# A change to a kernel

A Trainium2 kernel in raw Bass. Each change is traced through the code before it is run; then its result is given, and at the end why.

## The inputs

From the reference program:

~~~python
D_MODEL = 1024
BATCH = 1
SEQ = 256
DEPTH = 1
CHUNK = 64
MEM_LEN = 256
CONV_DIM = D_MODEL
CONV_WIDTH = 3
SB_HEADS = 16
SB_HEAD_DIM = 64
SB_DIM = SB_HEADS * SB_HEAD_DIM
SB_BLOCK = 128
X_HEADS = 4
X_HEAD_DIM = 256
X_DIM = X_HEADS * X_HEAD_DIM
N_BRANCH = 3
D_FF = 4 * D_MODEL
EPS = 1e-6
IN_SPLITS = [CONV_DIM, CONV_DIM, CONV_DIM, SB_DIM, SB_DIM, SB_DIM, X_DIM, N_BRANCH * D_MODEL]
IN_COLS = int(sum(IN_SPLITS))
DEPTH_2 = 2
FOX_HEADS = 8
FOX_HEAD_DIM = 64
FOX_WIDTH = FOX_HEADS * FOX_HEAD_DIM
RET_HEADS = 4
RET_HEAD_DIM = 128
RET_WIDTH = RET_HEADS * RET_HEAD_DIM
MIX_WIDTH = FOX_WIDTH + RET_WIDTH
IN_COLS_2 = 3 * FOX_WIDTH + FOX_HEADS + 4 * RET_WIDTH
D_FF_2 = 4 * D_MODEL
Q_BLOCK = 128
RET_CHUNK = 128
ROPE_BASE = 10000.0
LN_EPS = 1e-5
GN_EPS = 1e-5
DEEPNORM_ALPHA = (2 * DEPTH_2) ** 0.25
DEEPNORM_BETA = (8 * DEPTH_2) ** -0.25
_drawn_inputs = setup_inputs
def setup_inputs(seed=0):
    out = dict(first_inputs(seed))
    for name, value in second_inputs(seed + 1).items():
        if name != "x":
            out[name + "_2"] = value
    return out
def setup_inputs(seed=0):
    import zlib
    import numpy as np
    out = dict(_drawn_inputs(seed))
    spreads = {}
    factors = {'g_mix': 2.689,
     'g_mem': 8.0,
     'q_norm_g': 8.0,
     'k_norm_g': 8.0,
     'g_mlp': 3.034,
     'ret_gn_g_2': 8.0}
    for name, (base, spread) in spreads.items():
        noise = np.random.default_rng([zlib.crc32(name.encode()), seed]).standard_normal(out[name].shape)
        drawn = base * np.exp(spread * noise) if base else spread * noise
        out[name] = __import__('jax').numpy.asarray(drawn.astype(out[name].dtype))
    for name, factor in factors.items():
        out[name] = (out[name] * factor).astype(out[name].dtype)
    return out
~~~

## The kernel

This version passes the check below. Parts that the changes do not touch are left out, as marked.

~~~python
import numpy as np
import concourse.bass as bass
from concourse import mybir
from contextlib import ExitStack
F32 = mybir.dt.float32
F32R = mybir.dt.float32r
ALU = mybir.AluOpType
ACT = mybir.ActivationFunctionType
AX = mybir.AxisListType
P = 128
D = 1024
T = 256
KT = D // P
FF = 4 * D
HALF = KT * 256
LAYERS = 2
EPS_RMS, EPS_LN, EPS_GN = 1e-6, 1e-5, 1e-5
ALPHA = (2 * LAYERS) ** 0.25
# ... lines 19 to 26 left out
LFV, LFQ, LFK, LRQ, LFQ2, LFK2, LRK, LRG, LRV, LWO, LFFN = 0, 2, 3, 4, 6, 7, 8, 10, 12, 14, 18
HALVES2 = 50
EVACS1, EVACS2 = 60, 12
FOX_HEADS, RET_HEADS = 8, 4
# ... lines 31 to 37 left out
class Steps:
    def __init__(self, eng, sem, base=0):
        self.eng, self.sem, self.base, self.n = eng, sem, base, 0
    def mark(self, ins):
        ins.then_inc(self.sem, 1)
# ... lines 43 to 49 stand in the diff
        def sem(name):
            return ctx.enter_context(nc.semaphore(name))
        raw = sb("raw", [P, 2, HALF])
        w_hi = sb("w_hi", [P, 4, HALF], F32R)
        w_lo = sb("w_lo", [P, 4, HALF], F32R)
        H_hi, H_lo = sb("H_hi", [P, KT, T], F32R), sb("H_lo", [P, KT, T], F32R)
        R_hi, R_lo = sb("R_hi", [P, KT, T], F32R), sb("R_lo", [P, KT, T], F32R)
# ... lines 57 to 59 left out
        B5, B6, B7 = (sb(f"B{i}", [P, KT, T]) for i in (5, 6, 7))
# ... lines 61 to 63 left out
        sqh = sb("sqh", [P, 2, 512])
        rs = sb("rs", [P, 3, T])
# ... lines 66 to 70 left out
        ident, gt = cst[:, C_ID:C_ID + P], cst[:, C_GT:C_GT + P]
# ... lines 72 to 74 left out
        one_col = cst[:, C_ONE:C_ONE + 1]
# ... lines 76 to 78 left out
        kx, qx = B6, B7
# ... lines 80 to 85 left out
        g_mlp = B6[:, 0:4, :].rearrange("p a t -> p (a t)")
# ... lines 87 to 90 left out
        stats = rs[:, 0, 0:64].rearrange("p (m n) -> p m n", m=2)
        hid_s = spb[:, :, :, :].rearrange("p a b t -> p (a b t)")[:, 0:1024].rearrange(
            "p (a n) -> p a n", a=2)
        fq, fk = B1[:, 0:4, :], B1[:, 4:8, :]
# ... lines 95 to 102 left out
        rg, ro = (B6[:, 4 * i:4 * i + 4, :].rearrange("p a t -> p (a t)").rearrange("p (m n) -> p m n", m=2)
                  for i in range(2))
        gn_row = B1[:, 0:2, :].rearrange("p a t -> p (a t)")
        gn_stats = rs[:, 0, 64:192].rearrange("p (m n) -> p m n", m=2)
        rsig = sqh
        con = B7[:, :, :].rearrange("p a t -> p (a t)")[:, 0:CONSTS2]
        cos_b = con[:, C_COS:C_COS + 128].rearrange("p (m j) -> p m j", m=2)
        sin_b = con[:, C_SIN:C_SIN + 256].rearrange("p (m d j) -> p m d j", m=2, d=2)
        decay = con[:, C_DECAY:C_DECAY + 4 * T].rearrange("p (h n) -> p h n", h=4)
# ... lines 112 to 121 stand in the diff
        aps = ctx.enter_context(nc.psum_tensor("aps", [P, 4, 512], F32))
        raw_loaded = [sem("raw_loaded0"), sem("raw_loaded1")]
        names = """in_loaded0 in_loaded1 mem_loaded x_loaded par_loaded con_loaded lpar_loaded out_stored
            hi_ready lo_ready gemm_done evac act_step dve_step pads
            nsq nsum nvar nlog nrow nt nhi nlo resid acc_ready sqsum rows_loaded gn_row_loaded
            t_sq t_var t_log t_z t_tr
            up_tr
            staged_free conv_y cv_hi cv_lo
            sb_z sb_sp sb_soft sb_lb sb_t sb_arg sb_e sb_a sb_o sb_ohi sb_olo
            hsq hn_sum hn_var hn_log hn_row hn_norm
# ... lines 132 to 138 stand in the diff
        def acc(m, cp):
            return aps[:, 2 * m + cp, :]
        def wo_acc(m, cp):
            return gps[:, ((1, 2), (3, 0))[m][cp], :]
        def chunk(buf, m, j):
            return buf[:, m, 512 * j:512 * (j + 1)]
        def turned(m, j):
            return aps[:, 2 * m + j, :]
# ... lines 147 to 158 left out
        def retention_bank(h):
            return (aps[:, 0, :], aps[:, 1, :], gps[:, 1, :], gps[:, 3, :])[h]
        def retention_out(b):
            return (aps[:, 1, :], aps[:, 0, :])[b]
        def retention_turned(m):
            return aps[:, 2 + m, :]
        def rotated(u):
            return aps[:, u % 2, :]
# ... lines 167 to 171 left out
        def _(sp):
# ... lines 173 to 180 left out
            sp.dma_start(par[:, :], par1).then_inc(s["par_loaded"], 16)
            sp.dma_start(cst[:, :], con1).then_inc(s["par_loaded"], 16)
# ... lines 183 to 186 left out
            sp.dma_start(B7[:, :, :], mem_t.rearrange("(k p) t -> p k t", p=P)).then_inc(s["mem_loaded"], 16)
            sp.dma_start(lpar[:, :], par2[0]).then_inc(s["lpar_loaded"], 16)
            with sp.Fori(0, 17) as i:
                for a in range(2):
                    sp.wait_ge(s["lo_ready"], i * 2 + a + 3)
                    sp.dma_start(raw[:, a, :], w1[i * 2 + a + 4]).then_inc(raw_loaded[a], 16)
            sp.wait_ge(s["sb_z"], SB_PAIRS)
            sp.dma_start(X, x.rearrange("(m p) d -> p m d", p=P)).then_inc(s["x_loaded"], 16)
            def load_main(first, last):
                with sp.Fori(first, last) as i:
                    for a in range(2):
                        sp.wait_ge(s["lo_ready"], i * 2 + a + 37)
                        sp.dma_start(raw[:, a, :], w1[i * 2 + a + 38]).then_inc(raw_loaded[a], 16)
            load_main(0, 6)
            sp.wait_ge(s["cx_s"], X_HEADS)
            sp.dma_start(g_mlp, rows1[0:1, :].to_broadcast([P, D])).then_inc(s["rows_loaded"], 16)
            sp.dma_start(con, con2).then_inc(s["con_loaded"], 16)
# ... lines 204 to 206 left out
            for ly in range(LAYERS):
# ... lines 208 to 217 left out
                sp.wait_ge(s["fx_l"], 4 * ly + 4)
                sp.dma_start(gn_row, rows3[ly:ly + 1, :].to_broadcast([P, 4 * P])).then_inc(s["gn_row_loaded"], 16)
# ... lines 220 to 225 left out
                if ly + 1 < LAYERS:
                    sp.dma_start(lpar[:, :], par2[ly + 1]).then_inc(s["lpar_loaded"], 16)
# ... lines 228 to 237 left out
            for m in range(2):
                for j in range(2):
                    sp.wait_ge(s["t_z"], 4 * (N_LN + 2 * LAYERS - 2) + 2 * m + j + 1)
# ... lines 241 to 244 left out
        def _(act):
            st = Steps(act, s["act_step"])
            def split(h0, l, start=False):
                act.wait_ge(raw_loaded[raw_slot(l)], raw_count(h0, l))
                if not start:
                    act.wait_ge(s["gemm_done"], h0 + (l - 3))
                act.activation(w_hi[:, ring(l), :], raw[:, raw_slot(l), :], ACT.Copy)\
                   .then_inc(s["hi_ready"], 1)
            def split_gates(n):
                act.wait_ge(s["lpar_loaded"], 16 * (n + 1))
                act.activation(wf_hi[:, :], lpar[:, W_F:PARAMS2], ACT.Copy).then_inc(s["wf_hi_ready"], 1)
            def bank(l, ringsize=3):
                return gps[:, l % ringsize, :]
            def two(ap):
                return ap.rearrange("p (a t) -> p a t", a=2)
            def evac(dst, src, done, scale=1.0):
                act.wait_ge(s["gemm_done"], done)
                act.activation(dst, src, ACT.Copy, scale=scale).then_inc(s["evac"], 1)
            def rsqrt_start(v, tmp, r0, done):
                st.mark(act.activation(tmp, v, ACT.Ln))
                st.settle()
                act.activation(r0, tmp, ACT.Exp, scale=-0.5).then_inc(done, 1)
            def squares(src, sq, q0, q1, done):
                act.activation(sq[:, 2 * q0:2 * q1, 0:T], src[:, 2 * q0:2 * q1, :], ACT.Square)\
                   .then_inc(done, 1)
# ... lines 270 to 300 left out
            def up(h, l, uu, par_, a, fresh=False):
                act.wait_ge(s["gemm_done"], h + (l + 1))
# ... lines 303 to 310 left out
            def up_relu(h0, l0, ub, m):
                act.wait_ge(s["gemm_done"], h0 + (l0 + m + 1))
# ... lines 313 to 315 left out
            def up_hi(n, ub, m):
                act.wait_ge(s["up_tr"], 2 * n + m + 1)
                act.activation(Q_hi[:, 0:4, m * P:(m + 1) * P], four(up_bank(0, m)), ACT.Copy)\
                   .then_inc(s["ffn_hi"], 1)
            def ffn(h0, l0, n):
# ... lines 321 to 338 left out
                        split(hf, l0 + 10 + a)
                    split(hf, l0 + 12)
                    split(hf, l0 + 13)
                for a in range(2):
                    up(h0, l0 + 26 + a, ub + (14 + a), 1, a)
# ... lines 344 to 352 stand in the diff
                act.wait_ge(s["sb_o"], i + 1)
                act.activation(Q_hi[:, i, :], gps[:, 3, 0:T], ACT.Copy).then_inc(s["sb_ohi"], 1)
            def sb_softplus(i):
                act.wait_ge(s["sb_z"], i + 1)
                if i >= 2:
                    act.wait_ge(s["sb_o"], i - 1)
                b = spb[:, i % 2, :, :]
                st.mark(act.activation(b, aps[:, 0:2, 0:384], ACT.Abs))
                st.settle()
                st.mark(act.activation(b, b, ACT.Exp, scale=-1.0))
                st.settle()
                act.activation(b, b, ACT.Ln, bias=one_col).then_inc(s["sb_sp"], 1)
# ... lines 365 to 368 left out
            def head_squares(n):
                i = n % 4
                act.wait_ge(s["evac"], (MK + n if n < 4 else XQ + n - 4) + 1)
                if n >= 2:
                    act.wait_ge(s["hn_sum"], n - 1)
                act.activation(two(sqh[:, n % 2, :]), (kx if n < 4 else qx)[:, 2 * i:2 * i + 2, :],
                               ACT.Square).then_inc(s["hsq"], 1)
            def head_rsqrt(n):
                act.wait_ge(s["hn_var"], n + 1)
                rsqrt_start(rs[:, 2, :], rs[:, 0, :], rs[:, 1, :], s["hn_log"])
            def cx_out(h):
                act.wait_ge(s["cx_o"], h + 1)
                act.activation(ox[:, 2 * h:2 * h + 2, :], two(aps[:, 2, :]), ACT.Copy)\
                   .then_inc(s["cx_oe"], 1)
            def cx_copy(h):
# ... lines 384 to 386 left out
                act.activation(xpt, aps[:, 3, :], ACT.Copy).then_inc(s["cx_pt"], 1)
            def cx_exp(h):
# ... lines 389 to 391 left out
                for t in range(2):
                    act.activation(xp[:, t, :], aps[:, h % 2, t * T:(t + 1) * T], ACT.Exp,
                                   bias=small[:, 1, 2 * h + t:2 * h + t + 1], scale=1.0 / 16,
# ... lines 395 to 404 left out
            for h in range(FFN1):
                ps = bank(h)
# ... lines 407 to 431 left out
                elif h < WO1:
                    if (h - 36) % 4 == 1:
                        for m in range(2):
                            act.wait_ge(s["gemm_done"], h + 1)
                            act.wait_ge(s["staged_free"], staged_n + m - 1)
                            act.activation(gate[:, m, :], bank(h - 1 + m), ACT.Sigmoid).then_inc(s["evac"], 1)
# ... lines 438 to 470 left out
                if XQ <= h < XQ + 4:
                    i = h - XQ
                    act.wait_ge(s["gemm_done"], XQ)
# ... lines 474 to 485 left out
                if h == GATED["x"] - 1:
                    act.wait_ge(s["gemm_done"], h + 1)
# ... lines 488 to 497 left out
            for ly in range(LAYERS):
# ... lines 499 to 501 left out
                def fox_softplus():
                    act.wait_ge(s["f_gate"], ly + 1)
                    st.mark(act.activation(gate_tmp, gate_rows, ACT.Abs))
                    st.settle()
                    st.mark(act.activation(gate_tmp, gate_tmp, ACT.Exp, scale=-1.0))
                    st.settle()
                    act.activation(gate_tmp, gate_tmp, ACT.Ln, bias=one_col[0:FOX_HEADS, :]).then_inc(s["f_sp"], 1)
                def fox_out(c):
                    act.wait_ge(s["fx_o"], ly * 4 + c + 1)
                    act.activation(Q_hi[:, c, :], gps[:, 3, 0:T], ACT.Copy).then_inc(s["fx_ohi"], 1)
                def fox_copy(c):
                    act.wait_ge(s["fx_t"], ly * 4 + c + 1)
                    act.activation(fpt, aps[:, 2:4, 0:384], ACT.Copy).then_inc(s["fx_pt"], 1)
                def fox_exp(c):
                    act.wait_ge(s["fx_max"], ly * 4 + c + 1)
                    for hh in range(2):
                        for t, (c0, c1) in enumerate(((0, 128), (128, 384))):
                            i = 4 * c + 2 * hh + t
                            act.activation(fl[:, hh, c0:c1], fl[:, hh, c0:c1], ACT.Exp,
                                           bias=small[:, 1, i:i + 1], accum_out=small[:, 2, i:i + 1])\
                               .then_inc(s["fx_e"], 1)
                act.preload_act_table_set("natural_log_exp_and_others")
                def rotated_out(r):
                    act.wait_ge(s["rt_tr"], ly * 4 + r + 1)
                    act.activation((rq if r < 2 else rk)[:, :, (r % 2) * P:(r % 2 + 1) * P],
                                   four(rotated(r)), ACT.Copy).then_inc(s["rt_c"], 1)
                for l in range(LWO):
                    ps = bank(l + 2)
                    done = h0 + (l + 1)
# ... lines 531 to 538 stand in the diff
                        for m in range(2):
                            evac(turning[:, (l - LRQ) // 2 + m, :], bank(l + 1 + m), done)
                    elif l == LRG + 1:
                        for m in range(2):
                            act.wait_ge(s["gemm_done"], done)
                            act.activation(rsig[:, m, :], bank(LRG + 2 + m), ACT.Sigmoid).then_inc(s["rg_sig"], 1)
                    elif l == LRV + 1:
                        for m in range(2):
                            evac(rv[:, m, :], bank(LRV + 2 + m), done)
                    if l == LFV + 1:
                        act.wait_ge(s["f_mm"], ly + 1)
# ... lines 550 to 560 stand in the diff
                        rotated_out((l - 7) // 2)
                        rotated_out((l - 7) // 2 + 1)
                    if l <= LRV:
                        split(g0, p + l + 4)
                    if 4 <= l <= 10 and l % 2 == 0:
# ... lines 566 to 569 left out
                for m in range(2):
                    gs = gn_stats[:, m, :]
                    act.wait_ge(s["gn_v"], ly * 2 + m + 1)
                    st.mark(act.activation(gs[:, 52:56], gs[:, 32:36], ACT.Ln))
                    st.settle()
                    act.activation(gs[:, 36:40], gs[:, 52:56], ACT.Exp, scale=-0.5).then_inc(s["gn_log"], 1)
                for m in range(2):
                    gs = gn_stats[:, m, :]
                    act.wait_ge(s["gn_r"], ly * 2 + m + 1)
                    for h in range(RET_HEADS):
                        c = slice(h * P, (h + 1) * P)
                        ins = act.activation(ro[:, m, c], retention_out(m)[:, c], ACT.Identity,
                                             scale=gs[:, 44 + h:45 + h], bias=gs[:, 48 + h:49 + h])
                    ins.then_inc(s["gn_n"], 1)
                split(g0, p + LFFN)
                for m in range(2):
                    act.wait_ge(s["gn_tr"], ly * 2 + m + 1)
                    act.activation(operand(Q_hi, m, 1), four(retention_turned(m)), ACT.Copy)\
# ... lines 588 to 596 left out
        def _(dve):
# ... lines 598 to 607 left out
            def two(ap):
                return ap.rearrange("p (a t) -> p a t", a=2)
            def rsqrt(ps, scale, eps, v, r0, a, r, ready, log, count, done, between=None):
                dve.tensor_scalar(v, ps, scale, eps, ALU.mult, ALU.add).then_inc(ready, 1)
# ... lines 612 to 616 left out
            def newton(v, r0, a, r, done):
# ... lines 618 to 625 left out
                else:
                    ins.then_inc(done, 1)
# ... lines 628 to 677 left out
            def sum_done(n, m, j, last):
                if m == 0:
                    dve.wait_ge(s["acc_ready"], 2 * n + j + 1)
                else:
                    dve.wait_ge(s["gemm_done"], last - 1 + j)
            def mlp_norm(last):
# ... lines 684 to 686 left out
                def rooted(m):
                    dve.wait_ge(s["t_sq"], 2 * m + 2)
                    st.settle()
                    dve.tensor_scalar(stats[:, m, 14:15], stats[:, m, 20:21], stats[:, m, 21:22],
                                      EPS_RMS, ALU.add, ALU.add).then_inc(s["t_var"], 1)
# ... lines 692 to 706 left out
            def layer_norm(n, out, hi, lo, last):
# ... lines 708 to 719 left out
                def finished(m, j):
                    t = chunk(X, m, j)
                    dve.scalar_tensor_tensor(t, t, stats[:, m, 17:18], b_row[:, 512 * j:512 * (j + 1)],
                                             ALU.mult, ALU.add).then_inc(s["t_z"], 1)
# ... lines 724 to 797 left out
            def mask_diagonals(b, done):
# ... lines 799 to 801 left out
                ins.then_inc(done, 1)
            def sb_out(i):
                dve.wait_ge(s["sb_ohi"], i + 1)
                dve.tensor_tensor(Q_lo[:, i, :], gps[:, 3, 0:T], Q_hi[:, i, :].bitcast(F32),
                                  ALU.subtract).then_inc(s["sb_olo"], 1)
            def sb_parts(i):
# ... lines 808 to 814 left out
                dve.scalar_tensor_tensor(b, z, 0.0, b, ALU.min, ALU.subtract).then_inc(s["sb_lb"], 1)
            def sb_arg(i):
# ... lines 817 to 819 left out
                dve.tensor_tensor(b, b, aps[:, 2:4, 0:384], ALU.subtract).then_inc(s["sb_arg"], 1)
# ... lines 821 to 838 left out
            def cx_max(h):
# ... lines 840 to 843 left out
                dve.tensor_scalar(small[:, 1, 2 * h:2 * h + 2], small[:, 0, 2 * h:2 * h + 2],
                                  -1.0 / 16, None, ALU.mult).then_inc(s["cx_max"], 1)
# ... lines 846 to 859 left out
            for h in range(FFN1):
# ... lines 861 to 870 left out
                if CH <= h < MK:
                    dve.wait_ge(s["evac"], h + 1)
# ... lines 873 to 875 left out
                    if h < CB:
                        t = u[:, 2 * i:2 * i + 2, 2:T + 2]
                        dve.wait_ge(s["pads"], 1)
                        dve.tensor_tensor(t, t, sg, ALU.mult).then_inc(s["staged_free"], 1)
# ... lines 880 to 890 left out
                    else:
                        t = y[:, 2 * i:2 * i + 2, :]
                        dve.tensor_tensor(t, t, sg, ALU.mult).then_inc(s["staged_free"], 1)
                elif 36 <= h < WO1 and (h - 36) % 4 == 3:
                    for m in range(2):
                        dve.wait_ge(s["evac"], h + m)
# ... lines 897 to 899 left out
                        if h < GATED["x"]:
                            dve.tensor_tensor(t, sg, gg, ALU.mult).then_inc(s["staged_free"], 1)
                        else:
                            st.mark(dve.tensor_tensor(sg, sg, gg, ALU.mult))
                            st.settle()
                            dve.tensor_tensor(t, t, sg, ALU.add).then_inc(s["staged_free"], 1)
# ... lines 906 to 936 left out
                if h == GATED["x"] - 1:
                    for i in range(4):
                        dve.wait_ge(s["ox_hi"], i + 1)
                        dve.tensor_tensor(Q_lo[:, 2 * i:2 * i + 2, :], ox[:, 2 * i:2 * i + 2, :],
                                          Q_hi[:, 2 * i:2 * i + 2, :].bitcast(F32), ALU.subtract)\
# ... lines 942 to 952 left out
            for a in range(2):
                split(HALVES1, LFQ + a)
            dve.wait_ge(s["con_loaded"], 16)
            for ly in range(LAYERS):
                h0 = ly * HALVES2 + HALVES1
                p = 2 * ly
                g0 = h0 - p
                e0 = ly * EVACS2 + EVACS1
                def fox_decays():
# ... lines 962 to 981 stand in the diff
                    dve.tensor_reduce(top[:, 0:3:2], fl[:, :, 0:128], AX.X, ALU.max)
                    st.mark(dve.tensor_reduce(top[:, 1:4:2], fl[:, :, 128:384], AX.X, ALU.max))
                    st.settle()
                    dve.tensor_scalar(small[:, 1, 4 * c:4 * c + 4], top, -1.0, None, ALU.mult)\
                       .then_inc(s["fx_max"], 1)
                def fox_scale(c):
                    dve.wait_ge(s["fx_e"], ly * 16 + 4 * c + 4)
                    r = small[:, 3, 4 * c:4 * c + 4]
                    st.mark(dve.reciprocal(r, small[:, 2, 4 * c:4 * c + 4]))
                    st.settle()
                    first, second = blocks(r)
                    dve.tensor_tensor(fl[:, :, 0:128], fl[:, :, 0:128], first.to_broadcast([P, 2, P]), ALU.mult)
                    dve.tensor_tensor(fl[:, :, 128:384], fl[:, :, 128:384], second.to_broadcast([P, 2, T]),
                                      ALU.mult).then_inc(s["fx_p"], 1)
                def fox_out(c):
                    dve.wait_ge(s["fx_ohi"], ly * 4 + (c + 1))
                    dve.tensor_tensor(Q_lo[:, c, :], gps[:, 3, 0:T], Q_hi[:, c, :].bitcast(F32),
                                      ALU.subtract).then_inc(s["fx_oe"], 1)
                def rotate(u):
                    x = turning[:, u, :].rearrange("p (h d j) -> p h d j", h=4, d=2)
                    dve.wait_ge(s["evac"], e0 + evac_count((LRQ if u < 2 else LRK) + u % 2))
                    if u:
                        dve.wait_ge(s["rt_x"], ly * 4 + u)
                    for d in range(2):
                        st.mark(dve.tensor_tensor(rott[:, :, d, :], x[:, :, 1 - d, :],
                                                  sin_b[:, u % 2, d, :].unsqueeze(1).to_broadcast([P, 4, 64]), ALU.mult))
                    st.settle()
                    st.mark(dve.tensor_tensor(x, x, cos_b[:, u % 2, :].unsqueeze(1).unsqueeze(1)
                                              .to_broadcast([P, 4, 2, 64]), ALU.mult))
                    st.settle()
                    dve.tensor_tensor(x, x, rott, ALU.add).then_inc(s["rt_x"], 1)
                def retention_mask(h):
                    sc = (aps[:, 0, :], aps[:, 1, :], gps[:, 1, :], gps[:, 3, :])[h]
                    dve.wait_ge(s["rn_s"], ly * 4 + h + 1)
                    dve.tensor_tensor(inner[:, h, 0:256], sc[:, 0:256], decay[:, h, :], ALU.mult)
                    ins = dve.tensor_tensor(inner[:, h, 256:384], sc[:, 256:384], decay[:, h, 0:128], ALU.mult)
                    if h % 2:
                        ins.then_inc(s["rn_m"], 1)
                def gated(m):
                    dve.wait_ge(s["rg_sig"], ly * 2 + m + 1)
                    dve.tensor_tensor(rg[:, m, :], gps[:, (LRG + 2 + m) % 3, :], rsig[:, m, :], ALU.mult)\
                       .then_inc(s["rg_t"], 1)
                def scaled_gate(m):
                    dve.wait_ge(s["rg_t"], ly * 2 + m + 1)
                    st.mark(dve.tensor_tensor(rg[:, m, :], rg[:, m, :], gn_row, ALU.mult))
# ... lines 1027 to 1034 stand in the diff
                        fox_max((l - 4) // 2)
                    if l == 12:
                        for h in range(RET_HEADS):
                            retention_mask(h)
                    if l <= LRV:
                        split(g0, p + l + 4)
# ... lines 1041 to 1051 left out
                def gn_moments(m):
# ... lines 1053 to 1056 left out
                    st.mark(ins)
# ... lines 1058 to 1060 left out
                    st.mark(ins)
                    st.settle()
                    dve.tensor_scalar(gs[:, 32:36], gs[:, 25:32:2], EPS_GN, None, ALU.add).then_inc(s["gn_v"], 1)
                    dve.wait_ge(s["gn_v"], ly * 2 + m + 1)
                def gn_root(m):
# ... lines 1066 to 1068 left out
                    dve.scalar_tensor_tensor(gs[:, 48:52], gs[:, 24:31:2], -1.0, gs[:, 44:48], ALU.mult, ALU.mult)\
                       .then_inc(s["gn_r"], 1)
                def gn_gated(m):
                    dve.wait_ge(s["gn_n"], ly * 2 + m + 1)
                    dve.tensor_tensor(ro[:, m, :], ro[:, m, :], rg[:, m, :], ALU.mult).then_inc(s["gn_y"], 1)
                def gn_lo(m):
                    dve.wait_ge(s["gn_hi"], ly * 2 + m + 1)
                    dve.tensor_tensor(operand(Q_lo, m, 1), four(retention_turned(m)),
                                      operand(Q_hi, m, 1).bitcast(F32), ALU.subtract).then_inc(s["gn_lo"], 1)
# ... lines 1078 to 1088 left out
                split(g0, p + LFFN + 1)
                layer_norm(ly * 2, wo_acc, R_hi, R_lo, h0 + LFFN)
                ffn(g0, p + LFFN, ly + 1)
                more = ly + 1 < LAYERS
                layer_norm(ly * 2 + 1, acc, H_hi if more else None, H_lo, h0 + HALVES2)
# ... lines 1094 to 1099 stand in the diff
                r = ring(l)
                def product(w, op, k, nt, start=False, stop=False):
                    c = k * 256 + nt * P
                    return pe.matmul(gps[:, bank_, nt * T:(nt + 1) * T], w[:, r, c:c + P], op[:, k, :],
                                     start=start, stop=stop, skip_group_check=True)
# ... lines 1105 to 1118 left out
            def rows_first(h0, l, bank_, op_hi, op_lo, split_count=None):
# ... lines 1120 to 1125 left out
                ins.then_inc(s["gemm_done"], 1)
# ... lines 1127 to 1144 left out
            def tokens_half(h0, l, g, banks, op_hi, op_lo, second_free=None, freed="evac"):
# ... lines 1146 to 1149 left out
                tokens_part(l, gps[:, banks[1], :], 1, g, op_hi, op_lo, start=(g == 0), stop=(g == 1))\
                    .then_inc(s["gemm_done"], 1)
# ... lines 1152 to 1164 left out
            def tokens_after_norm(h0, l, n, banks, op_hi, op_lo, src, ready, count):
                for m in range(2):
                    turn(n, m, src, ready, count)
                    for g in range(2):
# ... lines 1169 to 1172 left out
                        if m == 1:
                            ins.then_inc(s["gemm_done"], 1)
# ... lines 1175 to 1179 left out
            def ffn(h0, l0, n, src, ready, count):
# ... lines 1181 to 1185 left out
                def down(h, l, par_, uu, first=False):
                    pe.wait_ge(s["hidden"], uu)
                    for a in range(2):
# ... lines 1189 to 1191 left out
                        ins.then_inc(s["gemm_done"], 1)
                def last_down(l, par_, uu):
                    pe.wait_ge(s["hidden"], uu)
                    for m in range(2):
                        for a in range(2):
                            pe.wait_ge(s["lo_ready"], h0 + (l + a + 1))
                            ins = tokens_part(l + a, acc(m, a), m, par_, Q_hi, Q_lo, stop=True)
                            ins.then_inc(s["acc_ready" if m == 0 else "gemm_done"], 1)
# ... lines 1200 to 1288 left out
            sum_tiles(B5, (0, 1), aps[:, 3, 0:T], True, True).then_inc(s["nsum"], 1)
            for h in range(FFN1):
                if 3 <= h < WO1:
                    pe.wait_ge(s["evac"], h - 2)
# ... lines 1293 to 1325 left out
                elif h < WO1 + 2:
                    pe.wait_ge(s["lo_ready"], h + 1)
                    for m in range(2):
# ... lines 1329 to 1331 left out
                        if m == 1:
                            ins.then_inc(s["gemm_done"], 1)
                        if h == WO1:
                            turn_merged(1, m)
                elif h == WO1 + 2:
                    for m in range(2):
                        for a in range(2):
# ... lines 1339 to 1341 left out
                            ins.then_inc(s["acc_ready" if m == 0 else "gemm_done"], 1)
                if h == MEM0 + 2:
                    pe.wait_ge(s["nrow"], 1)
                    pe.wait_ge(s["sqsum"], 2)
                    sum_tiles(B5, (0, 1), aps[:, 3, 0:T], True, True).then_inc(s["nsum"], 1)
                if SB0 <= h <= SB0 + 18 and h % 2 == 0:
                    t = (h - SB0) // 2
                    if t == 2:
                        pe.wait_ge(s["evac"], CC)
                    if t >= 2:
                        sb_values(t - 2)
                    if t < SB_PAIRS:
                        if t == 0:
                            pe.wait_ge(s["evac"], SV)
# ... lines 1356 to 1368 left out
            pe.wait_ge(s["evac"], EVACS1)
            ffn(0, FFN1, 0, scaled, s["t_z"], 0)
            pe.wait_ge(s["con_loaded"], 16)
            for ly in range(LAYERS):
# ... lines 1373 to 1376 left out
                def fox_scores(c):
                    if c >= 1:
                        pe.wait_ge(s["fx_l"], ly * 4 + c)
                    if c == 2:
                        pe.wait_ge(s["rt_c"], ly * 4 + 2)
                    for hh in range(2):
# ... lines 1383 to 1398 stand in the diff
                    pe.wait_ge(s["fx_p"], ly * 4 + c + 1)
                    if c >= 1:
                        pe.wait_ge(s["fx_pt"], ly * 4 + c)
                    for hh in range(2):
                        for j in range(3):
                            ins = pe.transpose(aps[:, 2 + hh, j * P:(j + 1) * P],
                                               fl[:, hh, j * P:(j + 1) * P], ident)
                    ins.then_inc(s["fx_t"], 1)
                def fox_values(c):
                    pe.wait_ge(s["fx_pt"], ly * 4 + c + 1)
                    if c >= 1:
                        pe.wait_ge(s["fx_oe"], ly * 4 + c)
                    for hh in range(2):
                        d = 64 * (2 * c + hh)
                        o = gps[64 * hh:64 * hh + 64, 3, :]
                        pt = fpt[:, hh, :]
# ... lines 1415 to 1417 left out
                    ins.then_inc(s["fx_o"], 1)
                def turn_rotated(u):
                    pe.wait_ge(s["rt_x"], ly * 4 + u + 1)
                    for h in range(RET_HEADS):
                        c = slice(h * P, (h + 1) * P)
                        ins = pe.transpose(rotated(u)[:, c], turning[:, u, c], ident)
                    ins.then_inc(s["rt_tr"], 1)
                def retention_values(m):
                    o = retention_out(m)
                    for h in range(RET_HEADS):
# ... lines 1428 to 1430 left out
                        if m == 1:
                            ins = pe.matmul(o[:, c], inner[:, h, 256:384], rv[:, 1, c], start=False, stop=True,
                                            skip_group_check=True)
# ... lines 1434 to 1440 left out
                def w_out():
                    def half_ready(l):
                        pe.wait_ge(s["lo_ready"], h0 + (l + 1))
                    def free(l):
                        pe.wait_ge(s["evac"], e0 + evac_count(l))
# ... lines 1446 to 1455 left out
                    tokens_part(p + LWO, wo_acc(1, 0), 1, 0, Q_hi, Q_lo, start=True)\
                        .then_inc(s["gemm_done"], 1)
# ... lines 1458 to 1460 left out
                    tokens_part(p + LWO + 1, wo_acc(1, 1), 1, 0, Q_hi, Q_lo, start=True)\
                        .then_inc(s["gemm_done"], 1)
                    turn_retention(1)
                    for m in range(2):
                        for a in range(2):
# ... lines 1466 to 1469 left out
                            ins.then_inc(s["acc_ready" if m == 0 else "gemm_done"], 1)
                pe.wait_ge(s["ffn_relu"], ly * 16 + 16)
                for l in range(LWO):
                    if l > LFQ and (l in (LFK, LFQ2, LFK2) or l % 2 == 0):
                        pe.wait_ge(s["evac"], e0 + evac_count(l - 3))
# ... lines 1475 to 1506 left out
                    if 4 <= l <= 10 and l % 2 == 0:
                        if l in (4, 8):
                            pe.wait_ge(s["evac"], e0 + evac_count(l - 1))
# ... lines 1510 to 1514 left out
                    if l in (7, 11):
                        pe.wait_ge(s["fx_l"], ly * 4 + (l - 3) // 2)
                        turn_rotated((l - 7) // 2)
                        turn_rotated((l - 7) // 2 + 1)
                    if l == 12:
# ... lines 1520 to 1523 left out
                        pe.wait_ge(s["fx_oe"], ly * 4 + 3)
# ... lines 1525 to 1528 left out
def shape_constants():
# ... lines 1530 to 1548 left out
    block = np.where(i[None, :] <= i[:, None], 0.0, -3.0e38)
# ... lines 1550 to 1552 left out
def kernel(**inputs):
# ... lines 1554 to 1576 left out
    w1 = np.concatenate(
# ... lines 1578 to 1582 left out
    w2 = []
    for ly in range(LAYERS):
        w = a["w_in_2"][ly]
        fq, fk = halves(w[:, 0:512]), halves(w[:, 512:1024])
        w2.append(np.concatenate(
            [value_halves(w[:, 1024:1536]), fq[0:1], fk[0:1], value_halves(w[:, 1544:2056]), fq[1:2], fk[1:2],
# ... lines 1589 to 1591 left out
    w2 = np.concatenate(w2)
    def cols(v):
        return v.reshape(-1, P).T
    par1 = np.concatenate([cols(a[n]) for n in ("g_mix", "g_mem", "q_norm_g", "k_norm_g")]
                          + [cols(a["conv_w"][0, j]) for j in range(3)], axis=1)
    par2 = np.stack([np.concatenate(
        [np.pad(a["b_forget_2"][ly], (0, P - FOX_HEADS))[:, None],
         a["w_in_2"][ly][:, 1536:1544].reshape(KT, P, FOX_HEADS).transpose(1, 0, 2).reshape(P, -1)], axis=1)
        for ly in range(LAYERS)])
    rows2 = np.stack([np.concatenate([a[f"ln{i}_{n}_2"][ly] for n in "gb"])
                      for ly in range(LAYERS) for i in (1, 2)])
    con1, con2 = shape_constants()
    arrays = {"mem_t": a["mem"][0].T, "x_t": a["x"][0].T, "x": a["x"][0], "w1": w1, "w2": w2,
              "rows1": a["g_mlp"][0:1], "rows2": rows2, "rows3": a["ret_gn_g_2"].reshape(LAYERS, 4 * P), "par1": par1, "par2": par2, "con1": con1, "con2": con2}
    arrays = {k: np.ascontiguousarray(v) for k, v in arrays.items()}
    nc = bacc.Bacc("TRN2", target_bir_lowering=False, num_devices=1)
# ... lines 1608 to 1613 stand in the diff
~~~

## The check

Each version is built for the chip and then run in the instruction-level simulator with its race detector on. The run must end, and the outputs must be finite and agree with the reference within bounds. A version can fail by a data race, a semaphore race, a deadlock, NaN or inf, wrong values, a read of memory that it has not written, or a refusal by the build. The simulator fills memory that was never written with NaN and refuses most reads of bytes that still belong to an earlier tile.

## Change 1, to the kernel above

~~~diff
--- before.py
+++ after.py
@@ -43,7 +43,7 @@
         self.n += 1
     def settle(self):
         self.eng.wait_ge(self.sem, self.base + self.n)
-def build(nc, mem_t, x_t, x, w1, w2, rows1, rows2, rows3, par1, par2, con1, con2, out):
+def build(nc, mem_t, x_t, x, w1, w2, rows1, rows2, rows3, par1, par2, con1, con2, turns, out):
     with ExitStack() as ctx:
         def sb(name, shape, dt=F32):
             return ctx.enter_context(nc.sbuf_tensor(name, shape, dt))
@@ -112,10 +112,9 @@
         causal = con[:, C_CAUSAL:C_CAUSAL + 384]
         gate_rows = soft[0:FOX_HEADS, 0, 0:T]
         gate_tmp = soft[0:FOX_HEADS, 1, 0:T]
-        decays = rs[:, :, :].rearrange("p a t -> p (a t)")[0:FOX_HEADS, 256:640]
-        picks = R_lo[0:FOX_HEADS, 0:4, :].rearrange("p a t -> p (a t)").rearrange("p (h q) -> p h q", h=FOX_HEADS)
-        decays_hi = R_hi[0:FOX_HEADS, 0:2, :].rearrange("p a t -> p (a t)")[:, 0:384]
-        decays_lo = R_hi[0:FOX_HEADS, 2:4, :].rearrange("p a t -> p (a t)")[:, 0:384]
+        decays = rs[:, :, :].rearrange("p a t -> p (a t)")[0:FOX_HEADS, 256:512]
+        bias = B6[:, :, :].rearrange("p h (t k) -> p h t k", t=2)
+        past_bias = sqh[:, :, :].rearrange("p a (h k) -> p (a h) k", h=4)
         fl = spb[:, 0, :, :]
         fpt = spb[:, 1, :, :]
         gps = ctx.enter_context(nc.psum_tensor("gps", [P, 4, 512], F32))
@@ -132,7 +131,7 @@
             cx_s cx_max cx_exp cx_p cx_t cx_pt cx_o cx_oe ox_hi ox_lo
             mg mg_tr mg_hi mg_lo ffn_relu ffn_sq ffn_hi hidden
             wf_hi_ready wf_lo_ready f_mm f_gate
-            f_pick f_sp f_decay f_dhi f_dlo fx_s fx_l fx_max fx_e fx_p fx_t fx_pt fx_o fx_ohi fx_oe
+            f_sp f_decay f_out f_in fx_s fx_l fx_max fx_e fx_p fx_t fx_pt fx_o fx_ohi fx_oe
             rt_x rt_tr rt_c rg_sig rg_t rn_s rn_m rn_o gn_v gn_log gn_r gn_n gn_y gn_tr gn_hi gn_lo""".split()
         s = {n: sem(n) for n in names}
         block = ctx.enter_context(nc.Block())
@@ -344,9 +343,6 @@
                     split(h0, l0 + 30 + a)
                 if n < LAYERS:
                     split(h0, l0 + 32)
-                    act.wait_ge(s["gemm_done"], h0 + (l0 + 28))
-                    act.activation(picks, ident[0:FOX_HEADS, 0:FOX_HEADS].unsqueeze(2)
-                                   .to_broadcast([FOX_HEADS, FOX_HEADS, P]), ACT.Copy).then_inc(s["f_pick"], 1)
                     split(h0, l0 + 33)
                     split_gates(n)
             def sb_out(i):
@@ -531,8 +527,7 @@
                     if l < LFQ:
                         evac(fv[:, l, :], ps, done)
                     elif l in (LFQ, LFQ2):
-                        c = l - LFQ
-                        evac(fq[:, c:c + 2 - c // 2, :] if c == 0 else fq[:, 2:4, :], two(ps), done, scale=0.125)
+                        evac(fq[:, 0:2, :] if l == LFQ else fq[:, 2:4, :], two(ps), done, scale=0.125)
                     elif l in (LFK, LFK2):
                         evac(fk[:, 0:2, :] if l == LFK else fk[:, 2:4, :], two(ps), done)
                     elif l in (LRQ + 1, LRK + 1):
@@ -550,11 +545,6 @@
                         act.activation(gate_rows, gps[0:FOX_HEADS, 3, 0:T], ACT.Identity,
                                        bias=lpar[0:FOX_HEADS, B_F:B_F + 1]).then_inc(s["f_gate"], 1)
                         fox_softplus()
-                    if l == LFQ:
-                        act.wait_ge(s["f_decay"], ly + 1)
-                        act.activation(decays_hi, decays, ACT.Copy).then_inc(s["f_dhi"], 1)
-                    if 7 <= l <= 13 and l % 2:
-                        fox_out((l - 7) // 2)
                     if 6 <= l <= 12 and l % 2 == 0:
                         fox_copy((l - 6) // 2)
                     if l in (7, 11):
@@ -962,20 +952,25 @@
                     dve.wait_ge(s["f_sp"], ly + 1)
                     st.mark(dve.scalar_tensor_tensor(gate_tmp, gate_rows, 0.0, gate_tmp, ALU.min, ALU.subtract))
                     st.settle()
-                    st.mark(dve.tensor_tensor_scan(decays[:, 128:384], one_col[0:FOX_HEADS, :].to_broadcast([FOX_HEADS, T]),
-                                                   gate_tmp, 0.0, ALU.mult, ALU.subtract))
+                    dve.tensor_tensor_scan(decays, one_col[0:FOX_HEADS, :].to_broadcast([FOX_HEADS, T]),
+                                           gate_tmp, 0.0, ALU.mult, ALU.subtract).then_inc(s["f_decay"], 1)
+                def fox_bias(i):
+                    heads = slice(4 * i, 4 * i + 4)
+                    diagonal = causal[:, 0:P].unsqueeze(1).unsqueeze(1).to_broadcast([P, 4, 2, P])
+                    dve.wait_ge(s["f_in"], 48 * ly + 16 * (i + 2))
+                    st.mark(dve.tensor_tensor(bias[:, heads, :, :], bias[:, heads, :, :], diagonal, ALU.add))
                     st.settle()
-                    dve.tensor_copy(decays[:, 0:128], decays[:, 128:256]).then_inc(s["f_decay"], 1)
-                def fox_decays_lo():
-                    dve.wait_ge(s["f_dhi"], ly + 1)
-                    dve.wait_ge(s["f_decay"], ly + 1)
-                    dve.tensor_tensor(decays_lo, decays, decays_hi.bitcast(F32), ALU.subtract)\
-                       .then_inc(s["f_dlo"], 1)
                 def fox_max(c):
                     dve.wait_ge(s["fx_s"], ly * 4 + c + 1)
                     if c >= 1:
                         dve.wait_ge(s["fx_t"], ly * 4 + c)
-                    dve.tensor_tensor(fl, aps[:, 0:2, 0:384], causal.unsqueeze(1).to_broadcast([P, 2, 384]), ALU.add)\
+                    if c % 2 == 0:
+                        fox_bias(c // 2)
+                    heads = slice(2 * c, 2 * c + 2)
+                    scores = aps[:, 0:2, 0:384].rearrange("p h (t k) -> p h t k", t=3)
+                    masked = fl.rearrange("p h (t k) -> p h t k", t=3)
+                    dve.tensor_tensor(masked[:, :, 0:3:2, :], scores[:, :, 0:3:2, :], bias[:, heads, :, :], ALU.add)
+                    dve.tensor_tensor(masked[:, :, 1, :], scores[:, :, 1, :], past_bias[:, heads, :], ALU.add)\
                        .then_inc(s["fx_l"], 1)
                     dve.wait_ge(s["fx_l"], ly * 4 + c + 1)
                     top = small[:, 3, 4 * c:4 * c + 4]
@@ -1027,8 +1022,6 @@
                 for l in range(LWO):
                     if l == LFV + 1:
                         fox_decays()
-                    if l == LFQ:
-                        fox_decays_lo()
                     if 7 <= l <= 13 and l % 2:
                         fox_out((l - 7) // 2)
                     if 4 <= l <= 10 and l % 2 == 0:
@@ -1094,6 +1087,16 @@
                 if more:
                     for a in range(2):
                         split(g0, p + HALVES2 + LFQ + a)
+        @block.gpsimd
+        def _(pool):
+            for ly in range(LAYERS):
+                pool.wait_ge(s["f_decay"], ly + 1)
+                pool.dma_start(turns[ly], decays).then_inc(s["f_out"], 16)
+                pool.wait_ge(s["f_out"], 16 * (ly + 1))
+                pool.dma_start(past_bias, turns[ly:ly + 1, :, 0:P].to_broadcast([P, FOX_HEADS, P]))\
+                    .then_inc(s["f_in"], 16)
+                pool.dma_start(B6[:, 0:4, :], turns[ly:ly + 1, 0:4, :].to_broadcast([P, 4, T])).then_inc(s["f_in"], 16)
+                pool.dma_start(B6[:, 4:8, :], turns[ly:ly + 1, 4:8, :].to_broadcast([P, 4, T])).then_inc(s["f_in"], 16)
         @block.tensor
         def _(pe):
             def rows_part(l, bank_, op_hi, op_lo, nts, ks, split_count=None):
@@ -1383,16 +1386,7 @@
                         q, k = (b[64 * hh:64 * hh + 64, c, :] for b in (fq, fk))
                         pe.matmul(aps[:, hh, 0:128], q[:, 0:128], k[:, 0:128], start=True, stop=False,
                                   skip_group_check=True)
-                        pe.matmul(aps[:, hh, 128:384], q[:, 128:256], k, start=False, stop=False,
-                                  skip_group_check=True)
-                    if c == 0:
-                        pe.wait_ge(s["f_pick"], ly + 1)
-                        pe.wait_ge(s["f_dlo"], ly + 1)
-                    for hh in range(2):
-                        pick = picks[:, 2 * c + hh, :]
-                        pe.matmul(aps[:, hh, 0:384], pick, decays_hi, start=False, stop=False,
-                                  skip_group_check=True)
-                        ins = pe.matmul(aps[:, hh, 0:384], pick, decays_lo, start=False, stop=True,
+                        ins = pe.matmul(aps[:, hh, 128:384], q[:, 128:256], k, start=False, stop=True,
                                         skip_group_check=True)
                     ins.then_inc(s["fx_s"], 1)
                 def fox_transpose(c):
@@ -1608,6 +1602,7 @@
     args = [nc.dram_tensor(k, v.shape, mybir.dt.from_np(v.dtype), kind="ExternalInput").ap()
             for k, v in arrays.items()]
     out = nc.dram_tensor("out", (T, D), F32, kind="ExternalOutput").ap()
-    build(nc, *args, out)
+    turns = nc.dram_tensor("turns", (LAYERS, FOX_HEADS, T), F32, kind="Internal").ap()
+    build(nc, *args, turns, out)
     r = run(nc, [arrays], core_ids=[0])
     return np.ascontiguousarray(r.results[0]["out"]).reshape(1, T, D)
~~~

### Trace

1. Hunks in order.
- `build` gains `turns`, an Internal DRAM tensor of (2, 8, 256) F32.
- `decays` shrinks to `rs` flat columns 256:512. `picks`, `decays_hi` and `decays_lo` go. `bias` views B6 as [P,8,2,128], and `past_bias` views `sqh` as [P,8,128].
- Semaphores `f_pick`, `f_dhi` and `f_dlo` go; `f_out` and `f_in` arrive.
- ACT `ffn` loses the `picks` write and its `gemm_done` wait.
- The ACT evacuation of `fq` is rewritten.
- The ACT layer loop loses five lines: the `decays_hi` copy under `l == LFQ`, and `if 7 <= l <= 13 and l % 2:` with `fox_out((l - 7) // 2)`.
- DVE: the scan signals `f_decay` itself, `fox_bias` is new, and `fox_max` adds `bias` and `past_bias`.
- The DVE loop loses `fox_decays_lo()`.
- A Pool block with four DMAs per layer is new.
- PE `fox_scores` drops the pick matmuls; `stop=True` moves to the second q·k matmul.
- `kernel` allocates `turns`.

2. The `fq` evacuation. The old expression at c = 0 gave `fq[:, 0:2, :]`, since 2 - 0//2 = 2. LFQ2 gave `fq[:, 2:4, :]`. The new form gives the same slices, so nothing changes.

3. Arithmetic of the bias. Score columns 0:128 are query block 0 on keys 0:128. Columns 128:384 are query block 1 on keys 0:256. With t=3, block 0 takes bias t=0 (keys 0:128), block 2 takes bias t=1 (keys 128:256), and block 1 takes `past_bias`, loaded from `turns[..., 0:P]`. The causal triangle is added to both halves of `bias`. The old matmuls added the same key-only row through `picks`, with the first 128 values duplicated. The values agree.

4. Head coverage. c=0 calls `fox_bias(0)` on heads 0:4, c=1 uses 2:4, c=2 calls `fox_bias(1)` on heads 4:8, and c=3 uses 6:8. Each mask is added once per layer to freshly loaded bytes, and `mark`/`settle` stands between that add and its reader.

5. PSUM accumulation. Per bank, `aps[:, hh, 0:128]` starts with `start=True`, which clears the bank's bits. The second matmul has `start=False` on columns 128:384, whose bits are clear, so it overwrites. Its `stop=True` ends the group; the last instruction signals `fx_s`. This is sound.

6. Are operands legal? The `fox_max` adds read one PSUM tensor and one SBUF tensor each, which VectorE may do. The Pool DMAs touch DRAM and SBUF only. Broadcasting happens on the DRAM source side. The partition dimension of each SBUF destination is dim 0. New SBUF space is zero.

7. DRAM read after write. `pool.wait_ge(s["f_out"], 16 * (ly + 1))` stands between the store of `turns[ly]` and its three reads. The store in turn waits for `f_decay` at ly+1, which the scan now carries. That closes it.

8. Does B6 still belong to someone when Pool writes it? In layer 0 `g_mlp` is B6[0:4]; its DVE readers in `mlp_norm` precede the layer loop on the DVE queue, and `fox_decays` comes later. In layer 1 the last DVE use of `ro` is `gn_gated`, before `layer_norm` and the next `f_decay`. The PE readers of `ro` are reached through `gn_lo` and the norm before that. The exact transpose lines are left out.

9. Can the sigmoid writing `rsig` = `sqh` at l = LRG+1 = 11 overtake `past_bias` reads of c=3? ACT runs `fox_exp` under `4 <= l <= 10`, whose body is left out. If it calls `fox_exp((l - 4) // 2)`, then l=10 waits `fx_max` at 4, behind both adds on DVE, and ACT is in order. The printed function supports that closure, though its call is not shown.

10. `f_in` counts. Layer 0 sends 16 for `past_bias`, 16 for B6[0:4] and 16 for B6[4:8], with no wait between them. `fox_bias(0)` waits for 32 and `fox_bias(1)` for 48. Are 32 counts necessarily the first two DMAs? The Trainium skill page on DMA says two in flight sharing a semaphore can fill each other's count, and that DMAs on one queue are not ordered at completion. So 32 could include increments of the third. This is a real weakness. Whether the race detector models this queue loosely enough to report it is not shown. The wait at 48 is complete for layer 0, and layer 1's increments follow DVE's later `f_decay`.

11. Removed waits. The `picks` block took a `gemm_done` wait with it, needed only for R_lo. `f_dhi`, `f_dlo` and `f_pick` have no remaining printed waiter: `fox_decays_lo` and the PE waits go too.

12. The removed `fox_out` call on ACT. ACT's function still reads `act.wait_ge(s["fx_o"], ly * 4 + c + 1)` and writes `Q_hi[:, c, :]` with `.then_inc(s["fx_ohi"], 1)`. The hunk goes from 11 lines to 6, so the call is deleted and not replaced. Is there another producer of `fx_ohi`? None is printed. The old loop at l = 7, 9, 11, 13 supplied c = 0, 1, 2, 3, all four counts per layer, so the unprinted lines had no need of another call.

13. Who waits on it? DVE keeps `if 7 <= l <= 13 and l % 2:` with `fox_out((l - 7) // 2)`. At l=7, layer 0, it executes `dve.wait_ge(s["fx_ohi"], ly * 4 + (c + 1))`, that is, at least 1. The semaphore stays at 0, so DVE stops there.

14. Consequences. `fx_oe` stays at 0. PE's `fox_values(1)` waits `fx_oe` at 1 and cannot pass. DVE also never reaches `fox_max(2)` at l=8, so `fx_l` stops at 2 and PE's later waits on 3 fail. DVE's weight splits stop as well, so `lo_ready` and the SP loads stall. No engine can release the wait, and this holds for every schedule and both layers.

15. Weighing. The stall at DVE l=7 is certain from printed lines. The `f_in` wait of 32 comes earlier, at l=4, and is a possible semaphore race if the detector treats the Pool DMAs as completing in any order. The B6 and `sqh` accesses appear ordered, and the values are right. The certain fault ranks first: the run is expected to hang with DVE waiting on `fx_ohi`, with a semaphore race on `f_in` as the alternative.

Verdict before the run: it deadlocks (chance of passing: 3 in 100).

### Result

The version failed with a semaphore race.

~~~text
SemaphoreRace: DVE (I-2478) waits for semaphore $182 f_in >= 32, which can be met by Pool (I-3325) (incremented it to 16), Pool (I-3326) (incremented it to 32) and also by Pool (I-3326) (incremented it to 32), Pool (I-3327) (incremented it to 48): on hardware the wait may pass after either.
~~~

## Trying a fix

Step 10 found this fault: `f_in` at 32 can be met by Pool I-3325 and I-3326, or with help from I-3327. Only 48 per layer proves all three loads. The ACT call of `fox_out` that steps 12 and 13 found missing needs restoring too.

~~~diff
--- before.py
+++ after.py
@@ -546,4 +546,6 @@
                                        bias=lpar[0:FOX_HEADS, B_F:B_F + 1]).then_inc(s["f_gate"], 1)
                         fox_softplus()
+                    if 7 <= l <= 13 and l % 2:
+                        fox_out((l - 7) // 2)
                     if 6 <= l <= 12 and l % 2 == 0:
                         fox_copy((l - 6) // 2)
@@ -958,5 +960,5 @@
                     heads = slice(4 * i, 4 * i + 4)
                     diagonal = causal[:, 0:P].unsqueeze(1).unsqueeze(1).to_broadcast([P, 4, 2, P])
-                    dve.wait_ge(s["f_in"], 48 * ly + 16 * (i + 2))
+                    dve.wait_ge(s["f_in"], 48 * (ly + 1))
                     st.mark(dve.tensor_tensor(bias[:, heads, :, :], bias[:, heads, :, :], diagonal, ALU.add))
                     st.settle()
~~~

Both bias calls wait for 48 in layer 0 and 96 in layer 1, so every load of the layer has landed. Layer 1's increments follow the next `f_decay`, which DVE signals after its layer 0 waits. ACT again supplies four `fx_ohi` counts per layer. The remaining risk is a reuse race on B6, `sqh` or `soft` behind left-out lines; the printed orderings make that less likely than a pass. Chance of passing: 83 in 100.

The patched version passed the check.

The run confirms that the waits at 48 and 96 close the race and that the restored ACT `fox_out` call fits; no run tested either hunk alone, and the patched version was not run on a chip. The patch cures the race but adds more order than needed: `fox_bias(0)` touches only `B6[:, 0:4, :]`, yet now waits for the load of `B6[:, 4:8, :]`, so DVE cannot add the bias for the first two head pairs until that load has landed too.

## Why change 1 failed

The rule that decides the case is that a wait may not be satisfiable by an increment ordered neither after the wait nor after the increments it counts. The Trainium skill's DMA page gives the reason on the chip: DMAs in flight together can fill each other's count on a shared semaphore.

Before the change nothing of this kind existed here: the decays reached PE through ACT and DVE copies that each had their own semaphore, without a DMA.

The result on a chip could be wrong too. By the DMA page, the count can be reached while part of `past_bias` or `B6[:, 0:4, :]` is still old, so DVE would add the mask to stale bytes or use a stale bias. Such a chip outcome was not run.

The trace in hindsight. Step 10 found the exact defect and cited the right rule, then left it open with "Whether the race detector models this queue loosely enough to report it is not shown". Step 15 therefore called it only possible and ranked the hang first. The check names semaphore races, and nothing orders the third load behind DVE's wait or behind the first two loads, so the ambiguity exists on every schedule. DVE reaches it in `fox_max(0)` at l = 4, before the `fx_ohi` wait at l = 7.

Steps 12 to 14 describe a second fault that the printed lines support: ACT lost its `fox_out` call while DVE kept its own. No run shows the hang, because the patched version restores the call in the same try that mends the wait.

Step 8 rests its closure for the PE readers of `ro` on transpose lines that are left out, so that closure is partial.

To carry over. When several DMAs without waits between them add to one semaphore, compare each wait with the total of all increments that are ordered neither after it nor after the increments it counts; a wait for less than that total does not identify the earlier DMAs. Rank such a wait against other certain faults by where the waiting engine meets it in program order.
